# A change to a kernel

A Trainium2 kernel in raw Bass. Each change is traced through the code before it is run; then its result is given, and at the end why.

## The inputs

From the reference program:

~~~python
D_MODEL = 1024
BATCH = 1
SEQ = 512
DEPTH = 2
DEC_BATCH = 1
DEC_SEQ = 32
PAST_LEN = 128
CHUNK = 64
Q_BLOCK = 128
N_A_LAYERS = DEPTH // 2
N_B_LAYERS = DEPTH - N_A_LAYERS
SB_HEAD_DIM = 64
SB_HEADS = D_MODEL // SB_HEAD_DIM
SB_WIDTH = SB_HEADS * SB_HEAD_DIM
MLA_NOPE = 128
MLA_ROPE = 64
MLA_V = 128
MLA_QK = MLA_NOPE + MLA_ROPE
MLA_HEADS = D_MODEL // MLA_V
MLA_WIDTH = MLA_HEADS * MLA_V
KV_LORA = D_MODEL // 2
Q_LORA = D_MODEL // 2
ROPE_THETA = 10000.0
EPS = 1e-6
NEG_BIG = -1e30
kernel_name = "sb_mla_yoco_stream_step"
_drawn_inputs = setup_inputs
def setup_inputs(seed: int = 0) -> dict:
    key = jax.random.key(seed)
    ks = iter(jax.random.split(key, 32))
    def nrm(shape, scale=1.0):
        return jax.random.normal(next(ks), shape, jnp.float32) * scale
    def gain(shape):
        return 1.0 + 0.1 * nrm(shape)
    d = D_MODEL
    return {
        "x_prompt": nrm((BATCH, SEQ, d)),
        "x_sample": nrm((DEC_BATCH, DEC_SEQ, d)),
        "cache_sb_k": nrm((N_A_LAYERS, DEC_BATCH, PAST_LEN, SB_HEADS, SB_HEAD_DIM)),
        "cache_sb_v": nrm((N_A_LAYERS, DEC_BATCH, PAST_LEN, SB_HEADS, SB_HEAD_DIM)),
        "cache_mla_latent": nrm((DEC_BATCH, PAST_LEN, KV_LORA)),
        "cache_mla_kpe": nrm((DEC_BATCH, PAST_LEN, MLA_ROPE)),
        "g_pre_a": gain((N_A_LAYERS, d)),
        "w_in_a": nrm((N_A_LAYERS, d, 4 * SB_WIDTH), d ** -0.5),
        "g_q_a": gain((N_A_LAYERS, SB_HEAD_DIM)),
        "g_k_a": gain((N_A_LAYERS, SB_HEAD_DIM)),
        "w_o_a": nrm((N_A_LAYERS, SB_WIDTH, d), SB_WIDTH ** -0.5),
        "g_kv": gain((d,)),
        "w_kv_a": nrm((d, KV_LORA + MLA_ROPE), d ** -0.5),
        "g_kv_a": gain((KV_LORA,)),
        "g_kpe": gain((MLA_ROPE,)),
        "w_kv_b": nrm((KV_LORA, MLA_HEADS * (MLA_NOPE + MLA_V)), KV_LORA ** -0.5),
        "g_knope": gain((MLA_NOPE,)),
        "g_pre_b": gain((N_B_LAYERS, d)),
        "w_in_b": nrm((N_B_LAYERS, d, Q_LORA + MLA_WIDTH), d ** -0.5),
        "g_qa": gain((N_B_LAYERS, Q_LORA)),
        "w_q_b": nrm((N_B_LAYERS, Q_LORA, MLA_HEADS * MLA_QK), Q_LORA ** -0.5),
        "g_qn": gain((N_B_LAYERS, MLA_NOPE)),
        "g_qp": gain((N_B_LAYERS, MLA_ROPE)),
        "w_o_b": nrm((N_B_LAYERS, MLA_WIDTH, d), MLA_WIDTH ** -0.5),
        "g_final": gain((d,)),
    }
def setup_inputs(seed=0):
    import zlib
    import numpy as np
    out = dict(_drawn_inputs(seed))
    spreads = {}
    factors = {'g_q_a': 3.416, 'g_knope': 8.0, 'g_pre_b': 5.516, 'g_qa': 8.0, 'g_qn': 8.0, 'g_qp': 8.0}
    for name, (base, spread) in spreads.items():
        noise = np.random.default_rng([zlib.crc32(name.encode()), seed]).standard_normal(out[name].shape)
        drawn = base * np.exp(spread * noise) if base else spread * noise
        out[name] = __import__('jax').numpy.asarray(drawn.astype(out[name].dtype))
    for name, factor in factors.items():
        out[name] = (out[name] * factor).astype(out[name].dtype)
    return out
~~~

## The kernel

This version passes the check below. Parts that the changes do not touch are left out, as marked.

~~~python
from contextlib import ExitStack
import numpy as np
import concourse.bass as bass
from concourse import mybir
F32 = mybir.dt.float32
F32R = mybir.dt.float32r
BF16 = mybir.dt.bfloat16
ALU = mybir.AluOpType
ACT = mybir.ActivationFunctionType
AX = mybir.AxisListType
P = 128
D = 1024
KD = D // P
SEQ, SMP, PAST = 512, 32, 128
NT = SEQ // P
TT = NT + 1
TOK = SEQ + SMP
# ... lines 18 to 20 left out
HD = 64
# ... lines 22 to 25 left out
NH = 8
MP = NH // 2
NOPE, ROPE, VD = 128, 64, 128
# ... lines 29 to 32 left out
LT = TT + 1
KEYS = TOK + PAST
SKEY = SMP + PAST
EPS = 1e-6
BIG = -1e30
G_OA, G_LAT, G_KPE, G_QA, G_GATE, G_D, G_OB = NP, NP + 2, NP + 3, NP + 4, NP + 5, NP + 7, NP + 7 + MP
LA = 320
LB = KV + ROPE - LA
# ... lines 41 to 46 left out
UNIT_A = [None] + [(h, i) for i in reversed(range(NT)) for h in range(2)]
OA = 1 + NT
CA = NT + 2
# ... lines 50 to 72 stand in the diff
ORDER = [NT] + list(range(NT))
UNIT_D = [None] + [(h, i) for h in range(2) for i in reversed(range(NT))]
CHUNKS = [("B", NT)] + [(w, t) for t in range(NT) for w in "QK"] + [("K", TT)]
CD = len(CHUNKS)
CHUNK_D = {s: n for n, s in enumerate(CHUNKS)}
TURN = {"B": "Z", "Q": "X", "K": "Y"}
SQ, SK = NT + 1, NT + 1
def chunk(n):
    return CHUNKS[n]
# ... lines 82 to 88 stand in the diff
         ("S", 2), ("T", 1), turn(1), chunk(3), ("S", 3), ("T", 2), turn(2), ("W", 1), ("V", 1), chunk(4), ("S", 4),
         ("T", 3), chunk(5), turn(3), ("T", 4), ("W", 2), ("S", 5), ("V", 2), turn(4), chunk(6), ("T", 5), ("S", 6),
# ... lines 91 to 97 stand in the diff
FILL_D = []
for _j in range(CD):
    FILL_D.append(chunk(_j))
    if _j:
        FILL_D.append(("N", _j - 1))
    if _j > 2:
        FILL_D.append(turn(_j - 3))
    if _j in (2, 4, 6, 8):
        FILL_D.append(("V", _j // 2 - 1))
    if _j in (5, 7, 8, 9):
        FILL_D.append(("W", (5, 7, 8, 9).index(_j)))
FILL_D += [("N", CD - 1), turn(CD - 3), turn(CD - 2)]
LAST_D = [("P", TT),
          ("S", 0), ("R", 0), ("H", 0), ("S", 1), ("R", 1), ("H", 1), ("T", 0), ("S", 2), ("R", 2),
          ("E", 0), ("H", 2), ("T", 1), ("O", 0), ("S", 3), ("R", 3), ("E", 1), ("H", 3), ("T", 2), ("U", 0),
          ("S", 4), ("R", 4), ("E", 2), ("F", 0), ("H", 4), ("T", 3), ("S", 5), ("R", 5), ("E", 3),
# ... lines 114 to 119 stand in the diff
        return 0, 512
    if G_LAT <= g <= G_GATE + 1:
# ... lines 122 to 129 stand in the diff
    pos = np.zeros(TT * P, np.float32)
    pos[:SEQ] = np.arange(SEQ)
    pos[SEQ:TOK] = PAST + np.arange(SMP)
# ... lines 133 to 135 left out
def build(nc, a, out, scratch):
# ... lines 137 to 152 left out
    with ExitStack() as ctx:
        base = (nc.sbuf_base + 63) // 64 * 64
        arena = nc.sbuf_usable_end - base
        at = [0]
# ... lines 157 to 166 left out
        def alias(name, shape, off, dt=F32):
            return place(name, shape, dt, off)
        ident = keep("ident", [P, P])
# ... lines 170 to 172 left out
        g_qk = keep("g_qk", [P, 2, 2, HD])
# ... lines 174 to 176 left out
        g_kp = keep("g_kp", [P, ROPE])
# ... lines 178 to 180 left out
        cos_t = keep("cos_t", [P, TT, ROPE // 2])
        sin_t = keep("sin_t", [P, TT, ROPE])
        hs, o = alias("hs", [P, KD, SMP], o_rope)
        g_s, _ = alias("g_s", [P, 2, HD], o)
# ... lines 185 to 188 left out
        sq_pe = keep("sq_pe", [P, ROPE])
        o_pe = at[0]
# ... lines 191 to 196 stand in the diff
        row_ss = keep("row_ss", [P, 3, TT])
        row_ms = keep("row_ms", [P, 3, TT])
# ... lines 199 to 212 left out
        gt_f = alias("gt_f", [P, KD * TOK], o_gt)[0]
        x_in, _ = alias("x_in", [P, TT, D], o_gt)
# ... lines 215 to 218 left out
        smpn, o = alias("smpn", [P, 2, P], o)
# ... lines 220 to 224 left out
        vc, o = alias("vc", [P, 2, P], o)
        kct, o = alias("kct", [P, 2, SKEY], o)
        sgate, o = alias("sgate", [P, 2, TOK], o)
# ... lines 228 to 230 left out
        wts, o = alias("wts", [P, 2, 2 * SMP], o)
# ... lines 232 to 248 left out
        kpet, o_d = alias("kpet", [P, SKEY], o)
# ... lines 250 to 265 left out
        q2n, o = alias("q2n", [P, 2, 2, TOK], o_ht)
        q2s, o = alias("q2s", [P, 2, SMP], o)
        k2t, o = alias("k2t", [P, 2, 2, KEYS], o)
# ... lines 269 to 274 left out
        v2, o = alias("v2", [P, 2, 2, LT, P], o_d)
# ... lines 276 to 288 left out
        same = alias("same", [P, P], top - 512)[0]
# ... lines 290 to 292 left out
        bank = [ctx.enter_context(nc.psum_tensor(f"bank{b}", [P, 512], F32)) for b in range(8)]
        XTB = [(bank[4], bank[5]), (bank[2], bank[3])]
        LAB, QAB = [bank[2], bank[0], bank[1]], [bank[1], bank[0]]
        PRJ, SCR, TRB, OUT, XB = bank[0:2], bank[2:4], bank[4:6], bank[6], bank[7]
        def sem(name):
            return ctx.enter_context(nc.semaphore(name))
# ... lines 299 to 307 left out
        s_normed = sem("s_normed")
        s_kout = sem("s_kout")
# ... lines 310 to 315 stand in the diff
        s_x2sum = sem("s_x2sum")
        s_x2out = sem("s_x2out")
# ... lines 318 to 380 left out
        s_score2 = sem("s_score2")
        s_scaled = sem("s_scaled")
# ... lines 383 to 388 stand in the diff
        s_ysum = sem("s_ysum")
        s_row_ss = sem("s_row_ss")
# ... lines 391 to 401 left out
        s_same = sem("s_same")
# ... lines 403 to 438 left out
        def sample_gated(k):
            c = k * TOK + SEQ
            return gt_f[:, bass.ds(c, SMP)]
# ... lines 442 to 456 left out
        def _(sp):
# ... lines 458 to 485 left out
            def load_late(g, js=range(PIECES)):
# ... lines 487 to 500 left out
                elif g < G_OB + 2:
                    if g == G_OB:
                        sp.wait_ge(s_proj2, CD * (MP - 1) + 1)
                    load_cols(g, w_ob, (g - G_OB) * 512, 512)
            def cache_pair(q, par):
                sp.dma_start(kc[:, par, :], ck[:, bass.ds(q * P, P)]).then_inc(s_kcd[par], 16)
                sp.dma_start(vc[:, par, :], cv[:, bass.ds(q * P, P)]).then_inc(s_vcd[par], 16)
# ... lines 508 to 537 left out
            def outputs(q, par):
# ... lines 539 to 544 left out
                sp.dma_start(ko_s[:, cols], smpn[SMP:2 * SMP, par, :]).then_inc(s_sout[par], 16)
                sp.dma_start(vo_s[:, cols], smpn[2 * SMP:3 * SMP, par, :]).then_inc(s_sout[par], 16)
            def step(p, par):
# ... lines 548 to 552 left out
                if not (isinstance(p, int) and (p + 2 >= NP or p < 0)):
                    sp.wait_ge(s_av, OA * p + 1)
# ... lines 555 to 589 left out
            for h in range(2):
                sp.dma_start(kpe[:, TT, h * ROPE:(h + 1) * ROPE], a["cache_mla_kpe"][0]).then_inc(s_latc, 16)
            load_late(G_QA)
            for i, t in enumerate(ORDER):
# ... lines 594 to 599 left out
                sp.dma_start(ko_[0, r0:r0 + n, :], kpe[0:n, t, 0:ROPE]).then_inc(s_latout, 16)
            for g in range(G_GATE, G_OB + 1):
                load_late(g)
            sp.wait_ge(s_proj2, CD * MP)
            sp.dma_start(g_fin[:, :], a["g_final"].rearrange("(a n) -> a n", a=1).to_broadcast([P, D])).then_inc(s_gfin, 16)
# ... lines 605 to 610 left out
            sp.wait_ge(s_score2, UA * MP)
# ... lines 612 to 625 left out
        def _(pe):
# ... lines 627 to 635 left out
            def sample_k(k):
                for j in range(4):
                    mm = pe.matmul(XB[j * SMP:(j + 1) * SMP, 0:P], hs[:, k, :],
                                   raw[:, k * 512 + j * P:k * 512 + (j + 1) * P], start=(k == 0), stop=(k == KD - 1),
                                   skip_group_check=True)
# ... lines 641 to 682 left out
            def xpose_a(q, par, t):
                if t == NT:
                    pe.wait_ge(s_smp_n, q + 1)
                    pe.wait_ge(s_xev, XA * q + t)
                    pe.transpose(XB[:, 0:P], smpn[:, par, :], ident[:, :]).then_inc(s_xpose, 1)
# ... lines 688 to 698 left out
            def xpose_cache(q, par):
                pe.wait_ge(s_kcd[par], 8 * (q - par) + 16)
                pe.wait_ge(s_xev, XA * q + TT)
                pe.transpose(XB[:, 0:P], kc[:, par, :], ident[:, :]).then_inc(s_xpose, 1)
# ... lines 703 to 708 left out
            def score_a(p, par, k):
                i = NT - 1 - k
                pe.wait_ge(s_stay, UA * p + 2 * k + 1)
                for h in range(2):
                    u = 1 + 2 * k + h
                    r = slice(h * HD, (h + 1) * HD)
                    pe.matmul(SCR[(par + u) % 2][:, 0:(i + 1) * P], qkt[r, par, 0, i * P:(i + 1) * P],
                              qkt[r, par, 1, 0:(i + 1) * P], start=True, stop=True).then_inc(s_score, 1)
            def turn_a(p, par, u):
# ... lines 718 to 722 left out
                for j, o in enumerate(offs):
                    mm = pe.transpose(TRB[ub][:, j * P:(j + 1) * P], wgt[:, ub, o:o + P], ident[:, :])
                mm.then_inc(s_tr, 1)
            def out_a(p, par, o):
                if begun(OA * p + o):
                    pe.wait_ge(s_odone, OA * p + o)
# ... lines 729 to 741 stand in the diff
                    pe.wait_ge(s_act_c, CA * p + NT)
                for j in range(i + 1):
                    for h in range(2):
# ... lines 745 to 750 stand in the diff
                st = [acol(gt[m], k, t) for m in range(2)]
                mv = [wcol(G_OA + nh, m, k, 0, 512, 512) for m in range(2)]
# ... lines 753 to 763 left out
            def residual_sample(nh):
# ... lines 765 to 767 left out
                for k in range(KD):
                    if k % 2 == 0:
                        pe.wait_ge(s_raw[k // 2], raw_count(G_OA + nh))
                    for j in range(4):
                        mm = pe.matmul(bank[2][j * SMP:(j + 1) * SMP, nh * P:(nh + 1) * P], sample_gated(k),
                                       raw[:, k * 512 + j * P:k * 512 + (j + 1) * P], start=(k == 0), stop=(k == KD - 1),
                                       skip_group_check=True)
                mm.then_inc(s_res_smp, 1)
            def step_a(p, par, att=True, ahead=True):
                for what, n in START_A if not att else PE_A if ahead else PE_Z:
# ... lines 778 to 781 left out
                    elif what in AHEAD:
                        q, qpar = p + 1, 1 - par
                        if what == "C":
                            proj_a(q, qpar, n)
                            if not att and n + 3 < NT:
                                turn_x(n + 3)
                        elif what == "M" and not (isinstance(q, int) and q + 1 >= NP):
                            sample_a(q + 1, q, MX)
                        elif what == "G":
                            gate_a(q, qpar, n)
                        elif what == "X":
# ... lines 793 to 795 left out
                    elif att:
                        if what == "S":
                            score_s(p, par)
                        elif what == "D":
                            score_a(p, par, n)
                        elif what == "T":
# ... lines 802 to 807 stand in the diff
                pe.wait_ge(s_xn, i + 1)
                for j in range(2):
                    if begun(2 * (i - 2) + j + 1):
                        pe.wait_ge(s_xt_lo, 2 * (i - 2) + j + 1)
                    for k in range(KD // 2):
                        K = j * KD // 2 + k
                        mm = pe.transpose(XTB[i % 2][j][:, k * P:k * P + n], x_in[0:n, t, K * P:(K + 1) * P],
                                          ident[0:n, 0:n])
# ... lines 816 to 818 left out
            pe.transpose(XB[:, 0:3 * KD], g_rows[:, :], ident[0:3 * KD, 0:3 * KD]).then_inc(s_gcol_t, 1)
# ... lines 820 to 839 left out
            def turn_x2(i):
                t = ORDER[i]
                pe.wait_ge(s_xn, TT + i + 1)
                for j in range(2):
# ... lines 844 to 846 left out
                    if t == NT:
                        pe.transpose(b[:, 0:P], xn[:, NT, j * P:(j + 1) * P], ident[:, :]).then_inc(s_ct, 1)
# ... lines 849 to 862 left out
            for t in range(NT):
# ... lines 864 to 870 left out
                if t == 0:
                    pe.wait_ge(s_same, 8)
# ... lines 873 to 898 left out
            def lat_turn(i):
# ... lines 900 to 913 left out
                pe.transpose(bank[5][:, 0:P], kpe[:, t, :], ident[:, :]).then_inc(s_latx, 1)
# ... lines 915 to 1007 left out
            def turn_qk(q, what, t):
                c = CHUNK_D[{"Z": "B", "X": "Q", "Y": "K"}[what], t]
                if what == "Z":
# ... lines 1011 to 1015 left out
                    pe.transpose(XB[:, P:P + SMP], qn2[0:SMP, 1, P:2 * P], ident[0:SMP, 0:SMP]).then_inc(s_xp2, 1)
                    return
                if what == "X":
# ... lines 1019 to 1024 left out
                src, n = (qn2, 4) if what == "X" else (kn2, 2)
                for m in range(n):
                    mm = pe.transpose(XB[:, m * P:(m + 1) * P], src[:, t % 2, m * P:(m + 1) * P], ident[:, :])
                mm.then_inc(s_xp2, 1)
            def score_d(p, par, u):
                ub = (par + u) % 2
                if begun(UA * p + u - 1):
                    pe.wait_ge(s_expd, UA * p + u - 1)
                if u == 0:
                    pe.wait_ge(s_xev2, CD * (p + 1))
# ... lines 1035 to 1045 stand in the diff
                pe.matmul(b[:, 0:(i + 1) * P], q2n[:, par, h, i * P:(i + 1) * P], k2t[:, par, h, 0:(i + 1) * P],
                          start=True, stop=False)
                for key in (krh, krl):
                    pe.matmul(b[:, 0:(i + 1) * P], qr[par][:, h, i * P:(i + 1) * P], key[:, 0:(i + 1) * P],
                              start=False, stop=key is krl)
                pe.matmul(b[:, i * P:(i + 1) * P], ident_b[:, :], chunk_mask[:, :], start=False, stop=True,
                          skip_group_check=True).then_inc(s_score2, 1)
            def turn_d(p, par, u):
# ... lines 1054 to 1058 left out
                for j, o in enumerate(offs):
                    mm = pe.transpose(TRB[ub][:, j * P:(j + 1) * P], prob[:, ub, o:o + P], ident[:, :])
                mm.then_inc(s_tr2, 1)
            def out_d(p, par, o):
                if begun(3 * p + o):
                    pe.wait_ge(s_od2, 3 * p + o)
                pe.wait_ge(s_wtev2, UA * p + (1 if o == 0 else 1 + NT * o))
                if o == 0:
                    pe.wait_ge(s_act2, CD * (p + 1))
# ... lines 1068 to 1080 stand in the diff
                    pe.wait_ge(s_go_hi, k + 1)
                    pe.wait_ge(s_go_lo, k + 1)
                if t == 0 and nh == 0:
                    piece(G_OB)(k)
                if t == 0 and nh == 0 and k == 0:
                    pe.wait_ge(s_act2, CD * MP)
                    pe.wait_ge(s_dve2, CD * MP)
# ... lines 1088 to 1093 left out
            def last_sample(nh):
                for j in range(PIECES):
                    pe.wait_ge(s_raw[j], raw_count(G_OB + nh))
                pe.wait_ge(s_xev2, CD * MP)
                pe.wait_ge(s_od2, 3 * (MP - 1) + 1)
                for k in range(KD):
                    for j in range(4):
                        mm = pe.matmul(XB[j * SMP:(j + 1) * SMP, nh * P:(nh + 1) * P], sg[:, k, SEQ:TOK],
                                       raw[:, k * 512 + j * P:k * 512 + (j + 1) * P], start=(k == 0), stop=(k == KD - 1),
                                       skip_group_check=True)
                mm.then_inc(s_ys_prod, 1)
            def step_d(p, par, att=True, ahead=True):
                for what, n in order_d(p, PE_D):
# ... lines 1107 to 1117 left out
                    elif att:
                        if what == "P":
                            turn_qk(p, "Y", n)
                        elif what in "EF":
                            last_product("EF".index(what), 0, n)
                        elif what == "U":
                            last_sample(0)
                        elif what == "S":
                            score_d(p, par, n)
                        elif what == "T":
# ... lines 1128 to 1133 stand in the diff
            pe.wait_ge(s_dve_c, CA * NP + 2 * NH)
            for p in range(MP):
                step_d(p, p % 2, ahead=p + 1 < MP)
            pe.wait_ge(s_expd, UA * MP)
# ... lines 1138 to 1147 left out
            for t in range(NT):
# ... lines 1149 to 1152 left out
                if t == 0:
                    pe.wait_ge(s_same, 8)
# ... lines 1155 to 1187 left out
        def _(act):
            def split_piece(g, j, slot, cols):
                n = cols // PIECES
                act.wait_ge(s_raw[j], raw_count(g))
                if gain_row(g):
                    for hi, _, w, scale in row_tiles(g, j, slot, cols):
                        last = nc.scalar.activation(hi, w, ACT.Copy, scale=scale)
                    last.then_inc(s_hi, 1)
# ... lines 1196 to 1204 left out
            def square_x(t):
                n = P if t < NT else SMP
                act.wait_ge(s_x_in[t], 16)
                if begun(XSEQ.index(t)):
                    act.wait_ge(s_row_ss, XSEQ.index(t))
# ... lines 1210 to 1234 left out
            def chunk_a(q, par, c):
# ... lines 1236 to 1243 left out
                if c == 0:
                    if begun(OA * (q - 1)):
                        act.wait_ge(s_av, OA * (q - 1))
# ... lines 1247 to 1255 left out
            def sample_a(g, par):
# ... lines 1257 to 1259 left out
                if begun(OA * (g - 2) + 1):
                    act.wait_ge(s_av, OA * (g - 2) + 1)
# ... lines 1262 to 1265 left out
                nc.scalar.activation(smpn[2 * SMP:P, par, :], XB[2 * SMP:P, 0:P], ACT.Copy).then_inc(s_smp_e, 1)
            def xev_a(q, par, t):
                act.wait_ge(s_xpose, XA * q + t + 1)
                if t == NT:
# ... lines 1270 to 1276 left out
                    nc.scalar.activation(sgate[:, par, SEQ:TOK], XB[:, 3 * SMP:P], ACT.Copy).then_inc(s_xev, 1)
# ... lines 1278 to 1291 left out
            def wtev_a(p, par, u):
                ub = (par + u) % 2
                act.wait_ge(s_tr, UA * p + u + 1)
                if u == 0:
                    if begun(OA * (p - 1) + 1):
                        act.wait_ge(s_av, OA * (p - 1) + 1)
# ... lines 1298 to 1302 left out
                if h == 0:
                    used = OA * p + NT - i - 1 - (1 if i >= 2 else 0)
                    if begun(used):
                        act.wait_ge(s_av, used)
# ... lines 1307 to 1459 left out
            def chunk_d(q, par, what, t):
# ... lines 1461 to 1465 left out
                if what == "B":
# ... lines 1467 to 1469 left out
                    for h in range(2):
                        r = slice(P + h * ROPE, P + (h + 1) * ROPE)
                        last = nc.scalar.activation(sqd[0:SMP, r], b[0:SMP, r], ACT.Square,
                                                    accum_out=ssq[0:SMP, c % 2, 2 + h:3 + h])
                    last.then_inc(s_act2, 1)
# ... lines 1475 to 1481 left out
                if t == 0:
                    if begun(3 * (q - 1)):
                        act.wait_ge(s_av2, 3 * (q - 1))
                nc.scalar.activation(v2[:, par, :, t, :], kv[:, :, 1, :], ACT.Copy).then_inc(s_act2, 1)
            def xev_d(q, par, what, t):
                c = CHUNK_D[{"Z": "B", "X": "Q", "Y": "K"}[what], t]
                act.wait_ge(s_xp2, CD * q + c + 1)
                if what == "Z":
# ... lines 1490 to 1492 left out
                    nc.scalar.activation(q2s[:, par, :], XB[:, P:P + SMP], ACT.Copy).then_inc(s_xev2, 1)
# ... lines 1494 to 1516 left out
            def wtev_d(p, par, u):
                ub = (par + u) % 2
                act.wait_ge(s_tr2, UA * p + u + 1)
                if u == 0:
                    if begun(3 * p - 2):
                        act.wait_ge(s_av2, 3 * p - 2)
# ... lines 1523 to 1527 left out
                if i == NT - 1:
                    if begun(3 * p + 2 * h):
                        act.wait_ge(s_av2, 3 * p + 2 * h)
# ... lines 1531 to 1535 left out
            def step_d(p, par, att=True, ahead=True):
                for what, n in order_d(p, ACT_D):
# ... lines 1538 to 1552 left out
                    elif att:
# ... lines 1554 to 1557 left out
                        elif what == "H":
                            act.wait_ge(s_proj2, CD * MP)
                            act.wait_ge(s_od2, 3 * (MP - 1) + (2 if n == KD - 2 else 0))
# ... lines 1561 to 1567 left out
            act.wait_ge(s_od2, 3 * MP)
# ... lines 1569 to 1590 left out
        def _(pool):
# ... lines 1592 to 1613 left out
            nc.gpsimd.memset(ident[:, :], 0.0).then_inc(s_pad, 1)
# ... lines 1615 to 1617 left out
            nc.gpsimd.memset(ht[0][:, KD * TOK:FLAT].bitcast(F32), 0.0).then_inc(s_pad, 1)
            nc.gpsimd.memset(ht[1][:, KD * TOK:FLAT].bitcast(F32), 0.0).then_inc(s_pad, 1)
            nc.gpsimd.memset(wgt[:, :, :], 0.0).then_inc(s_pad, 1)
            nc.gpsimd.memset(qs[:, :, :], 0.0).then_inc(s_pad, 1)
            nc.gpsimd.memset(smpn[:, :, :], 0.0).then_inc(s_pad, 1)
# ... lines 1623 to 1627 left out
            nc.gpsimd.tensor_copy(ident_b[:, :], ident[:, :]).then_inc(s_masks, 1)
# ... lines 1629 to 1641 left out
            nc.gpsimd.memset(chunk_mask[0:HD, HD:P], BIG).then_inc(s_masks, 1)
# ... lines 1643 to 1671 left out
            nc.gpsimd.memset(same[:, :], 0.0).then_inc(s_same, 1)
            for i in range(7):
                pool.wait_ge(s_same, i + 1)
                nc.gpsimd.affine_select(out=same[:, :], in_=same[:, :], compare_op=ALU.not_equal, fill=1.0,
                                        base=(i - 3) * SMP, pattern=[[-1, P]], channel_multiplier=1).then_inc(s_same, 1)
# ... lines 1677 to 1706 left out
            nc.gpsimd.memset(prob[:, 0, 0:SKEY], 0.0).then_inc(s_zeros_d, 1)
# ... lines 1708 to 1747 left out
        def _(dve):
            v = nc.vector
            def norm_x(t):
                n = P if t < NT else SMP
                dve.wait_ge(s_row_r, XSEQ.index(t) + 1)
# ... lines 1753 to 1768 left out
            def split_piece(g, j, slot, cols):
# ... lines 1770 to 1772 left out
                if gain_row(g):
                    for hi, lo, w, scale in row_tiles(g, j, slot, cols):
                        last = v.scalar_tensor_tensor(out=lo, in0=w, scalar=scale, in1=hi.bitcast(F32), op0=ALU.mult,
                                                      op1=ALU.subtract)
                    last.then_inc(s_lo, 1)
# ... lines 1778 to 1800 left out
            v.tensor_scalar(g_qk[:, 0, :, :], g_qk[:, 0, :, :], HD ** -0.5, None, ALU.mult).then_inc(s_gscale, 1)
            v.tensor_scalar(g_q[:, :], g_q[:, :], QK ** -0.5, None, ALU.mult).then_inc(s_gscale, 1)
            v.tensor_scalar(g_s[0:SMP, :, :], g_s[0:SMP, :, :], HD ** -0.5, None, ALU.mult).then_inc(s_gscale, 1)
# ... lines 1804 to 1808 left out
            def sums_a(q, par, c):
# ... lines 1810 to 1816 left out
                v.tensor_scalar(msq[:, sl, :], ssq[:, sl, :], 1.0 / HD, EPS, ALU.mult, ALU.add).then_inc(s_mean, 1)
            def scale_a(q, par, c):
# ... lines 1819 to 1828 left out
                v.tensor_tensor(both.rearrange("p (a d) -> p a d", a=4),
                                b[:, 0:2 * P].rearrange("p (a d) -> p a d", a=4),
                                rstd[:, sl, :].unsqueeze(2).to_broadcast([P, 4, HD]), ALU.mult).then_inc(s_dve_c, 1)
# ... lines 1832 to 1839 left out
            def gate_sample(q, par):
                dve.wait_ge(s_xev, XA * q + TT)
                v.tensor_tensor(sgate[:, par, SEQ:TOK], sgate[:, par, SEQ:TOK], sigm_s[:, :], ALU.mult).then_inc(s_sgs, 1)
            def sample_sums(g):
# ... lines 1844 to 1848 left out
                v.tensor_scalar(msq_s[r, :], ssq_s[r, :], 1.0 / HD, EPS, ALU.mult, ALU.add).then_inc(s_smp_ms, 1)
            def sample_norm(g, par):
# ... lines 1851 to 1856 left out
                for h in range(2):
                    last = v.scalar_tensor_tensor(out=smpn[r, par, h * HD:(h + 1) * HD], in0=smpr[r, h * HD:(h + 1) * HD],
                                                  scalar=rstd_s[r, h:h + 1], in1=g_s[r, h, :], op0=ALU.mult, op1=ALU.mult)
                last.then_inc(s_smp_n, 1)
            def weight_a(p, par, u):
                ub = (par + u) % 2
                dve.wait_ge(s_stay, UA * p + u + 1)
                r, n = (2 * SMP, SKEY) if u == 0 else (P, (UNIT_A[u][1] + 1) * P)
# ... lines 1865 to 1868 left out
                dve.wait_ge(s_left, UA * p + u + 1)
                if begun(UA * p + u - 1):
# ... lines 1871 to 1876 stand in the diff
                    if begun(p):
                        dve.wait_ge(s_ghi, p)
                    if begun(p):
# ... lines 1880 to 1886 stand in the diff
                v.tensor_tensor(gated[:, c], OUT[:, c], sgate[:, par, c], ALU.mult).then_inc(s_odone, 1)
            def step_a(p, par, att=True, ahead=True):
                for what, n in START_A if not att else DVE_A if ahead else DVE_Z:
                    if what == "C" and ahead:
                        if not att and n + 3 < NT:
                            x_lo(n + 3)
                        if not att and n == 0:
                            sample_sums(0)
                        sums_a(p + 1, 1 - par, n)
                    elif what == "N" and ahead:
                        scale_a(p + 1, 1 - par, n)
                        if not att and n == 0:
                            sample_norm(0, 0)
                    elif what == "M" and ahead and not (isinstance(p, int) and p + 2 >= NP):
                        sample_sums(p + 2)
                    elif what == "V" and ahead and not (isinstance(p, int) and p + 2 >= NP):
                        sample_norm(p + 2, par)
                    elif what == "G" and ahead:
                        gate_a(p + 1, 1 - par, n)
                    elif what == "E" and ahead:
                        gate_sample(p + 1, 1 - par)
                    elif what == "W":
# ... lines 1909 to 1912 left out
                    elif what == "H" and att:
                        out_lo(p)
                    elif what == "S" and att:
                        weight_a(p, par, 0)
                    elif what == "D" and att:
                        weight_a(p, par, 1 + 2 * n)
# ... lines 1919 to 1924 stand in the diff
            with dve.Fori(0, 2) as i:
                step_a(2 * i + 1, 1)
# ... lines 1927 to 1930 left out
            def add_x(t, nh):
                c = slice(nh * 512, (nh + 1) * 512)
# ... lines 1933 to 2057 left out
            def sums_d(q, par, what, t):
# ... lines 2059 to 2069 left out
                if what == "Q":
# ... lines 2071 to 2073 left out
                    v.tensor_reduce(ssq[:, sl, 2:4], by_head[:, :, NOPE:QK], AX.X, ALU.add).then_inc(s_sum2, 1)
# ... lines 2075 to 2083 left out
            def sample_norm_d(q, par, sl, b):
# ... lines 2085 to 2088 left out
                for h in range(2):
                    last = v.scalar_tensor_tensor(out=pe_tmp2[r, 0, h * ROPE:(h + 1) * ROPE],
# ... lines 2091 to 2093 left out
                last.then_inc(s_rope2, 1)
                v.scalar_tensor_tensor(out=qn2[:, 1, 0:P], in0=b[:, 0:P], scalar=rstd[:, sl, 0:1], in1=g_heads[:, :],
                                       op0=ALU.mult, op1=ALU.mult)
                for h in range(2):
                    last = v.tensor_copy(v2[r, par, h, NT, :], b[(h + 1) * SMP:(h + 2) * SMP, P:2 * P])
                last.then_inc(s_dve2, 1)
# ... lines 2100 to 2105 left out
                v.tensor_tensor(pe_tmp2[r, 2, :].rearrange("p (h s d) -> p h s d", h=2, s=2), swapped,
                                sin_t[r, NT, :].rearrange("p (s d) -> p s d", s=2).unsqueeze(1)
                                .to_broadcast([SMP, 2, 2, ROPE // 2]), ALU.mult).then_inc(s_rope2, 1)
                dve.wait_ge(s_rope2, n3 + 3)
                v.tensor_tensor(qn2[r, 1, P:2 * P], pe_tmp2[r, 1, :], pe_tmp2[r, 2, :], ALU.add).then_inc(s_nrm2, 1)
            def norm_d(q, par, what, t):
# ... lines 2112 to 2124 left out
                if what == "K":
                    for h in range(2):
                        last = v.scalar_tensor_tensor(out=kn2[:, t % 2, h * NOPE:(h + 1) * NOPE],
                                                      in0=b[:, h * 256:h * 256 + NOPE], scalar=rstd[:, sl, h:h + 1],
                                                      in1=g_kn[:, :], op0=ALU.mult, op1=ALU.mult)
                    last.then_inc(s_dve2, 1)
# ... lines 2131 to 2137 left out
                for h in range(2):
                    last = v.scalar_tensor_tensor(out=pe_tmp2[:, 0, h * ROPE:(h + 1) * ROPE],
                                                  in0=b[:, h * QK + NOPE:(h + 1) * QK], scalar=rstd[:, sl, 2 + h:3 + h],
                                                  in1=g_q[:, NOPE:QK], op0=ALU.mult, op1=ALU.mult)
                last.then_inc(s_rope2, 1)
                for h in range(2):
                    last = v.scalar_tensor_tensor(out=qn2[:, t % 2, h * NOPE:(h + 1) * NOPE],
                                                  in0=b[:, h * QK:h * QK + NOPE], scalar=rstd[:, sl, h:h + 1],
                                                  in1=g_q[:, 0:NOPE], op0=ALU.mult, op1=ALU.mult)
                last.then_inc(s_dve2, 1)
# ... lines 2148 to 2153 left out
                v.tensor_tensor(pe_tmp2[:, 2, :].rearrange("p (h s d) -> p h s d", h=2, s=2), swapped,
                                sin_t[:, t, :].rearrange("p (s d) -> p s d", s=2).unsqueeze(1)
                                .to_broadcast([P, 2, 2, ROPE // 2]), ALU.mult).then_inc(s_rope2, 1)
                dve.wait_ge(s_rope2, n3 + 3)
                v.tensor_tensor(pe_tmp2[:, 0, :], pe_tmp2[:, 1, :], pe_tmp2[:, 2, :], ALU.add).then_inc(s_nrm2, 1)
            def rows_d(par, u):
                ub = (par + u) % 2
                return (ub, 2 * SMP, SKEY) if u == 0 else (ub, P, (UNIT_D[u][1] + 1) * P)
            def max_d(p, par, u):
                ub, r, n = rows_d(par, u)
                dve.wait_ge(s_score2, UA * p + u + 1)
                v.tensor_reduce(neg_max[0:r, ub:ub + 1], SCR[ub][0:r, 0:n], AX.X, ALU.max,
                                negate=True).then_inc(s_negmax, 1)
            def scale_d(p, par, u):
                ub, r, n = rows_d(par, u)
                dve.wait_ge(s_expd, UA * p + u + 1)
                v.reciprocal(p_inv[0:r, ub:ub + 1], p_sum[0:r, ub:ub + 1]).then_inc(s_inv, 1)
# ... lines 2171 to 2181 stand in the diff
                v.tensor_tensor(head, OUT[:, 0:SEQ], head, ALU.mult).then_inc(s_od2, 1)
            def gated_lo(K):
                c = slice(K * SEQ, (K + 1) * SEQ)
# ... lines 2185 to 2191 stand in the diff
                            sem, count = last_reader_d(p)
                            dve.wait_ge(sem, count)
                        split_piece(g, n, g % 2, COLS[g])
                    elif what in "BQK" and ahead:
                        sums_d(p + 1, 1 - par, what, n)
                    elif what == "N" and ahead:
                        norm_d(p + 1, 1 - par, *CHUNKS[n])
                    elif what == "S" and att:
                        max_d(p, par, n)
                    elif what == "R" and att:
                        scale_d(p, par, n)
                    elif what == "H":
# ... lines 2204 to 2209 stand in the diff
                step_d(p, p % 2, ahead=p + 1 < MP)
            gated_lo(KD - 1)
            for j in range(1, PIECES):
                split_piece(G_OB + 1, j, (G_OB + 1) % 2, COLS[G_OB + 1])
            def add_y(t, nh):
                c = slice(nh * 512, (nh + 1) * 512)
                dve.wait_ge(s_yprod, 2 * NT + NT * nh + t + 1)
                v.tensor_tensor(x2e[:, t, c], bank[t][:, :], x2e[:, t, c], ALU.add).then_inc(s_ysum, 1)
            def scale_y(t, nh):
                c = slice(nh * 512, (nh + 1) * 512)
# ... lines 2220 to 2240 left out
            v.tensor_scalar(smp_ms[:, :], XB[:, 2 * P:2 * P + 1], 1.0 / D, EPS, ALU.mult, ALU.add).then_inc(s_ys_ms, 1)
            norm_y(0)
            dve.wait_ge(s_ys_r, 1)
            for nh in range(2):
                last = v.scalar_tensor_tensor(out=ys[:, nh, :], in0=ys[:, nh, :], scalar=smp_r[:, 0:1],
                                              in1=g_ys[:, nh, :], op0=ALU.mult, op1=ALU.mult)
            last.then_inc(s_ys_n, 1)
# ... lines 2248 to 2268 left out
~~~

## The check

Each version is built for the chip and then run in the instruction-level simulator with its race detector on. The run must end, and the outputs must be finite and agree with the reference within bounds. A version can fail by a data race, a semaphore race, a deadlock, NaN or inf, wrong values, a read of memory that it has not written, or a refusal by the build. The simulator fills memory that was never written with NaN and refuses most reads of bytes that still belong to an earlier tile.

## Change 1, to the kernel above

~~~diff
--- before.py
+++ after.py
@@ -50,23 +50,23 @@
 XA = TT + 1
 XSEQ = [NT] + list(range(NT))
 PE_A = [("C", 0), ("S", 0), ("C", 1), ("D", 0), ("X", 0), ("C", 2), ("X", 1), ("T", 0), ("D", 1), ("T", 1), ("O", 0),
-        ("C", 3), ("T", 2), ("M", 0), ("D", 2), ("O", 1), ("T", 3), ("X", 2), ("T", 4), ("D", 3), ("X", 3), ("G", 0),
+        ("C", 3), ("F", 0), ("T", 2), ("M", 0), ("D", 2), ("O", 1), ("T", 3), ("X", 2), ("T", 4), ("D", 3), ("X", 3), ("G", 0),
         ("X", 4), ("T", 5), ("T", 6), ("O", 2), ("Z", 0), ("T", 7), ("T", 8), ("O", 3), ("G", 1), ("O", 4)]
 ACT_A = [("W", 0), ("C", 0), ("W", 1), ("S", 0), ("C", 1), ("X", 0), ("W", 2), ("D", 0), ("T", 0), ("X", 1), ("C", 2),
          ("D", 1), ("T", 1), ("T", 2), ("C", 3), ("M", 0), ("D", 2), ("X", 2), ("T", 3), ("X", 3), ("D", 3), ("T", 4),
          ("G", 0), ("X", 4), ("T", 5), ("T", 6), ("T", 7), ("T", 8), ("W", 3), ("G", 1), ("Z", 0), ("H", 0)]
-DVE_A = [("C", 0), ("N", 0), ("C", 1), ("S", 0), ("N", 1), ("D", 0), ("O", 0), ("C", 2), ("W", 0), ("D", 1), ("C", 3),
-         ("N", 2), ("M", 0), ("N", 3), ("O", 1), ("D", 2), ("D", 3), ("O", 2), ("G", 0), ("O", 3), ("E", 0), ("W", 1), ("V", 0),
+DVE_A = [("C", 0), ("N", 0), ("C", 1), ("S", 0), ("N", 1), ("D", 0), ("F", 0), ("C", 2), ("W", 0), ("D", 1), ("C", 3),
+         ("O", 0), ("N", 2), ("M", 0), ("N", 3), ("O", 1), ("D", 2), ("D", 3), ("O", 2), ("G", 0), ("O", 3), ("E", 0), ("W", 1), ("V", 0),
          ("W", 2), ("W", 3), ("G", 1), ("O", 4), ("H", 0)]
 START_A = [("C", 0), ("N", 0), ("C", 1), ("N", 1), ("W", 0), ("X", 0), ("C", 2), ("N", 2), ("W", 1), ("X", 1), ("C", 3),
            ("N", 3), ("W", 2), ("M", 0), ("X", 2), ("G", 0), ("X", 3), ("W", 3), ("V", 0), ("X", 4), ("G", 1), ("Z", 0), ("E", 0)]
-PE_Z = [("S", 0), ("D", 0), ("R", 0), ("D", 1), ("T", 0), ("R", 1), ("T", 1), ("O", 0), ("R", 2), ("T", 2), ("D", 2),
+PE_Z = [("S", 0), ("D", 0), ("R", 0), ("D", 1), ("T", 0), ("R", 1), ("T", 1), ("O", 0), ("R", 2), ("T", 2), ("D", 2), ("F", 0),
         ("R", 3), ("O", 1), ("T", 3), ("R", 4), ("T", 4), ("D", 3), ("R", 5), ("O", 2), ("T", 5), ("R", 6), ("T", 6),
         ("R", 7), ("O", 3), ("R", 8), ("T", 7), ("R", 9), ("T", 8), ("R", 10), ("O", 4)]
 PE_Z += [("J", 0)] + [("R", r) for r in range(11, 3 * (KD - 1))]
 ACT_Z = [("S", 0), ("D", 0), ("T", 0), ("D", 1), ("T", 1), ("T", 2), ("D", 2), ("T", 3), ("T", 4), ("D", 3), ("T", 5),
          ("T", 6), ("T", 7), ("T", 8), ("H", 0), ("W", 0), ("W", 1)]
-DVE_Z = [("S", 0), ("D", 0), ("D", 1), ("O", 0), ("D", 2), ("O", 1), ("D", 3), ("O", 2), ("O", 3), ("O", 4), ("H", 0),
+DVE_Z = [("S", 0), ("D", 0), ("D", 1), ("F", 0), ("O", 0), ("D", 2), ("O", 1), ("D", 3), ("O", 2), ("O", 3), ("O", 4), ("H", 0),
          ("W", 0), ("W", 1)]
 RES_BANK = [0, 1, 7, 3, 0, 1, 3, 1]
 RES_FREE = {NT: 1, NT + 1: 2, NT + 2: 4, NT + 3: 6}
@@ -82,7 +82,7 @@
 def turn(n):
     return TURN[CHUNKS[n][0]], CHUNKS[n][1]
 PE_D = [chunk(0), ("P", TT), chunk(1), ("S", 0), ("S", 1), turn(0), chunk(2), ("T", 0), ("S", 2),
-        ("T", 1), turn(1), chunk(3), ("O", 0), ("S", 3), ("T", 2), turn(2), chunk(4), ("S", 4), ("T", 3),
+        ("T", 1), turn(1), chunk(3), ("O", 0), ("S", 3), ("T", 2), turn(2), ("A", 0), chunk(4), ("S", 4), ("T", 3),
         chunk(5), turn(3), ("T", 4), ("S", 5), ("O", 1), turn(4), chunk(6), ("S", 6), ("T", 5), turn(5), chunk(7), ("S", 7),
         ("T", 6), turn(6), ("S", 8), chunk(8), ("T", 7), ("T", 8), turn(7), chunk(9), turn(8), ("O", 2)]
 ACT_D = [chunk(0), ("P", TT), chunk(1), ("S", 0), turn(0), ("S", 1), chunk(2), ("T", 0), ("V", 0), ("W", 0),
@@ -91,7 +91,7 @@
          turn(5), chunk(7), ("T", 6), ("S", 7), turn(6), ("S", 8), ("W", 3), ("V", 3), chunk(8), ("T", 7), ("T", 8),
          turn(7), chunk(9), turn(8)]
 DVE_D = [chunk(0), ("N", 0), ("S", 0), chunk(1), ("R", 0), ("S", 1), ("N", 1), ("R", 1), chunk(2), ("S", 2), ("N", 2),
-         ("W", 0), ("R", 2), chunk(3), ("O", 0), ("S", 3), ("N", 3), ("R", 3), chunk(4), ("S", 4), ("N", 4), ("R", 4),
+         ("W", 0), ("R", 2), chunk(3), ("A", 0), ("S", 3), ("N", 3), ("R", 3), ("O", 0), chunk(4), ("S", 4), ("N", 4), ("R", 4),
          ("W", 1), chunk(5), ("S", 5), ("N", 5), ("R", 5), ("O", 1), ("W", 2), chunk(6), ("S", 6), ("N", 6), ("R", 6),
          chunk(7), ("S", 7), ("S", 8), ("N", 7), ("R", 7), ("R", 8), chunk(8), ("N", 8), ("W", 3), chunk(9), ("N", 9),
          ("O", 2)]
@@ -114,6 +114,9 @@
           ("F", 1), ("H", 5), ("T", 4), ("S", 6), ("R", 6), ("O", 1), ("E", 4), ("T", 5), ("S", 7),
           ("R", 7), ("E", 5), ("F", 2), ("T", 6), ("S", 8), ("R", 8), ("F", 3), ("T", 7), ("H", 6), ("F", 4),
           ("F", 5), ("T", 8), ("W", 0), ("E", 6), ("F", 6), ("O", 2)]
+LAST_V = [w if w != ("O", 0) else ("A", 0) for w in LAST_D]
+LAST_V.insert(LAST_V.index(("H", 3)), ("O", 0))
+LAST_D.insert(LAST_D.index(("H", 3)), ("A", 0))
 MX = sum(w == "X" for w, _ in PE_A[:PE_A.index(("M", 0))])
 def gain_row(g):
     if not isinstance(g, int) or g < NP:
@@ -122,8 +125,8 @@
         return (1, LA) if g == G_LAT else (1, LB) if g == G_KPE else (2, 512)
     return None
 AHEAD = {"C", "M", "G", "X", "Z", "Q", "K", "Y", "N", "B", "V"}
-def order_d(p, step):
-    return FILL_D if p < 0 else step if p + 1 < MP else LAST_D
+def order_d(p, step, last=LAST_D):
+    return FILL_D if p < 0 else step if p + 1 < MP else last
 def rope_tables():
     half = ROPE // 2
     inv = np.float32(10000.0) ** (-np.arange(half, dtype=np.float32) / np.float32(half))
@@ -191,6 +194,7 @@
         pe_tmp = keep("pe_tmp", [P, 3, ROPE])
         g_heads = alias("g_heads", [P, NOPE], o_pe + 4 * ROPE)[0]
         wts2 = alias("wts2", [P, 2, 2 * SMP], o_pe - 4 * ROPE)[0]
+        parts2 = alias("parts2", [P, VD], o_pe - 4 * ROPE)[0]
         ssq = keep("ssq", [P, 2, 4])
         msq = keep("msq", [P, 2, 4])
         rstd = keep("rstd", [P, 2, 4])
@@ -310,6 +314,8 @@
         s_act_c = sem("s_act_c")
         s_vout = [sem(f"s_vout{i}") for i in range(2)]
         s_av = sem("s_av")
+        s_av_parts = sem("s_av_parts")
+        s_av_copy = sem("s_av_copy")
         s_glo = sem("s_glo")
         s_x2d = [sem(f"s_x2d{i}") for i in range(TT)]
         s_rows_g = sem("s_rows_g")
@@ -383,6 +389,8 @@
         s_wtev2 = sem("s_wtev2")
         s_tr2 = sem("s_tr2")
         s_av2 = sem("s_av2")
+        s_av2_parts = sem("s_av2_parts")
+        s_av2_copy = sem("s_av2_copy")
         s_zeros_e = sem("s_zeros_e")
         s_go_hi = sem("s_go_hi")
         s_go_lo = sem("s_go_lo")
@@ -729,13 +737,14 @@
                 pe.wait_ge(s_wtev, UA * p + 2 * o + 1)
                 if o == 0:
                     pe.wait_ge(s_vcd[par], 8 * (p - par) + 16)
+                    own = slice(2 * SMP, 3 * SMP)
                     for h in range(2):
-                        r = slice(h * HD, (h + 1) * HD)
-                        c = slice(h * SMP, (h + 1) * SMP)
-                        pe.matmul(OUT[r, 0:SMP], vc[:, par, r], wts[:, 0, c], start=True, stop=False)
-                        mm = pe.matmul(OUT[r, 0:SMP], smpn[2 * SMP:3 * SMP, par, r], wts[2 * SMP:3 * SMP, 1, c],
-                                       start=False, stop=True)
-                    mm.then_inc(s_av, 1)
+                        r, c = slice(h * HD, (h + 1) * HD), slice(h * SMP, (h + 1) * SMP)
+                        pe.matmul(OUT[2 * h * SMP:(2 * h + 1) * SMP, 0:HD], wts[:, 0, c], vc[:, par, r],
+                                  start=True, stop=True, skip_group_check=True)
+                        mm = pe.matmul(OUT[(2 * h + 1) * SMP:(2 * h + 2) * SMP, 0:HD], wts[own, 1, c], smpn[own, par, r],
+                                       start=True, stop=True, skip_group_check=True)
+                    mm.then_inc(s_av_parts, 1)
                     return
                 i = NT - o
                 if o == 1:
@@ -745,6 +754,14 @@
                         r = slice(h * HD, (h + 1) * HD)
                         mm = pe.matmul(OUT[r, i * P:(i + 1) * P], vtok[:, par, j, r], wt[:, i % 2, j, h, :],
                                        start=(j == 0), stop=(j == i))
+                mm.then_inc(s_av, 1)
+            def fold_a(p, par):
+                pe.wait_ge(s_av_copy, p + 1)
+                for j in range(2):
+                    for h in range(2):
+                        r = slice(h * HD, (h + 1) * HD)
+                        mm = pe.matmul(OUT[r, HD:HD + SMP], wts[:, 0, :], ident[:, (2 * h + j) * SMP:(2 * h + j + 1) * SMP],
+                                       start=(j == 0), stop=(j == 1), skip_group_check=True)
                 mm.then_inc(s_av, 1)
             def residual_k(n, k):
                 t, nh = n % NT, n // NT
@@ -802,6 +819,8 @@
                             turn_a(p, par, n)
                         elif what == "O":
                             out_a(p, par, n)
+                        elif what == "F":
+                            fold_a(p, par)
             def turn_x(t):
                 n = P if t < NT else SMP
                 i = XSEQ.index(t)
@@ -1035,11 +1054,12 @@
                 b = SCR[ub]
                 if u == 0:
                     for h in range(2):
-                        r, o = slice(h * ROPE, (h + 1) * ROPE), slice(h * SMP, (h + 1) * SMP)
-                        pe.matmul(b[o, 0:SKEY], q2n[:, par, h, SEQ:TOK], k2t[:, par, h, SEQ:KEYS],
-                                  start=True, stop=False)
-                        mm = pe.matmul(b[o, 0:SKEY], q2s[r, par, :], kpet[r, :],
-                                       start=False, stop=True)
+                        pe.matmul(b[h * SMP:(h + 1) * SMP, 0:SKEY], q2n[:, par, h, SEQ:TOK], k2t[:, par, h, SEQ:KEYS],
+                                  start=True, stop=False, skip_group_check=True)
+                    for h in range(2):
+                        r = slice(h * ROPE, (h + 1) * ROPE)
+                        mm = pe.matmul(b[h * SMP:(h + 1) * SMP, 0:SKEY], q2s[r, par, :], kpet[r, :],
+                                       start=False, stop=True, skip_group_check=True)
                     mm.then_inc(s_score2, 1)
                     return
                 h, i = UNIT_D[u]
@@ -1068,13 +1088,22 @@
                     pe.wait_ge(s_dve2, CD * p + 1)
                     for h in range(2):
                         c = slice(h * SMP, (h + 1) * SMP)
-                        pe.matmul(OUT[:, c], v2[0:SMP, par, h, NT, :], wts2[0:SMP, 0, c], start=True, stop=False)
-                        mm = pe.matmul(OUT[:, c], v2[:, par, h, TT, :], wts2[:, 1, c], start=False, stop=True)
-                    mm.then_inc(s_av2, 1)
+                        pe.matmul(OUT[2 * h * SMP:(2 * h + 1) * SMP, 0:VD], wts2[0:SMP, 0, c], v2[0:SMP, par, h, NT, :],
+                                  start=True, stop=True, skip_group_check=True)
+                        mm = pe.matmul(OUT[(2 * h + 1) * SMP:(2 * h + 2) * SMP, 0:VD], wts2[:, 1, c], v2[:, par, h, TT, :],
+                                       start=True, stop=True, skip_group_check=True)
+                    mm.then_inc(s_av2_parts, 1)
                     return
                 for j in range(NT):
                     mm = pe.matmul(OUT[:, j * P:SEQ], v2[:, par, o - 1, j, :], wt2[:, j, j * P:SEQ],
                                    start=(j == 0), stop=(j == NT - 1))
+                mm.then_inc(s_av2, 1)
+            def fold_d(p):
+                pe.wait_ge(s_av2_copy, p + 1)
+                for j in range(2):
+                    mm = pe.matmul(OUT[:, VD:VD + 2 * SMP], parts2[:, :],
+                                   ident[:, :].rearrange("p (h j c) -> p h j c", h=2, j=2)[:, :, j, :],
+                                   start=(j == 0), stop=(j == 1))
                 mm.then_inc(s_av2, 1)
             def last_product(t, nh, k):
                 if nh == 0:
@@ -1128,6 +1157,8 @@
                             turn_d(p, par, n)
                         elif what == "O":
                             out_d(p, par, n)
+                        elif what == "A":
+                            fold_d(p)
             step_d(-1, 1, att=False)
             pe.wait_ge(s_zeros_d, 1)
             pe.wait_ge(s_masks, 7)
@@ -1871,6 +1902,9 @@
                     dve.wait_ge(s_tr, UA * p + u - 1)
                 v.tensor_tensor(wgt[0:r, ub, 0:n], left[0:r, ub, SEQ - n + 1:SEQ + 1], left[0:r, ub, SEQ - n:SEQ],
                                 ALU.subtract).then_inc(s_wgt, 1)
+            def parts_a(p):
+                dve.wait_ge(s_av_parts, p + 1)
+                v.tensor_scalar(wts[:, 0, :], OUT[:, 0:HD], 1.0, None, ALU.mult).then_inc(s_av_copy, 1)
             def gate_out(p, par, o):
                 dve.wait_ge(s_av, OA * p + o + 1)
                 if o == 0:
@@ -1880,7 +1914,7 @@
                         dve.wait_ge(s_glo, p)
                 if o == 0:
                     dve.wait_ge(s_sgs, p + 1)
-                    v.tensor_tensor(sample_gated(p), OUT[:, 0:SMP], sgate[:, par, SEQ:TOK],
+                    v.tensor_tensor(sample_gated(p), OUT[:, HD:HD + SMP], sgate[:, par, SEQ:TOK],
                                     ALU.mult).then_inc(s_odone, 1)
                     return
                 c = slice((NT - o) * P, (NT - o + 1) * P)
@@ -1919,6 +1953,8 @@
                         weight_a(p, par, 2 + 2 * n)
                     elif what == "O" and att:
                         gate_out(p, par, n)
+                    elif what == "F" and att:
+                        parts_a(p)
             step_a(-1, 1, att=False)
             dve.wait_ge(s_masks, 6)
             step_a(0, 0)
@@ -2171,11 +2207,14 @@
                 dve.wait_ge(s_inv, UA * p + u + 1)
                 v.tensor_scalar(prob[0:r, ub, 0:n], prob[0:r, ub, 0:n], p_inv[0:r, ub:ub + 1], None,
                                 ALU.mult).then_inc(s_scaled, 1)
+            def parts_d(p):
+                dve.wait_ge(s_av2_parts, p + 1)
+                v.tensor_scalar(parts2[:, :], OUT[:, 0:VD], 1.0, None, ALU.mult).then_inc(s_av2_copy, 1)
             def gate_out_d(p, o):
                 dve.wait_ge(s_av2, 3 * p + o + 1)
                 if o == 0:
                     heads = sg[:, 2 * p:2 * p + 2, SEQ:TOK]
-                    v.tensor_tensor(heads, OUT[:, 0:2 * SMP].rearrange("p (h c) -> p h c", h=2), heads,
+                    v.tensor_tensor(heads, OUT[:, VD:VD + 2 * SMP].rearrange("p (h c) -> p h c", h=2), heads,
                                     ALU.mult).then_inc(s_od2, 1)
                     return
                 head = sg[:, 2 * p + o - 1, 0:SEQ]
@@ -2185,7 +2224,7 @@
                 dve.wait_ge(s_go_hi, K + 1)
                 v.tensor_tensor(glo[:, c], sg[:, K, 0:SEQ], ghi[:, c].bitcast(F32), ALU.subtract).then_inc(s_go_lo, 1)
             def step_d(p, par, att=True, ahead=True):
-                for what, n in order_d(p, DVE_D):
+                for what, n in order_d(p, DVE_D, LAST_V):
                     if what == "W":
                         g = p + G_D + 2
                         if n == 0:
@@ -2204,6 +2243,8 @@
                         gated_lo(n)
                     elif what == "O" and att:
                         gate_out_d(p, n)
+                    elif what == "A" and att:
+                        parts_d(p)
             dve.wait_ge(s_lo, PIECES * (G_D + 1))
             step_d(-1, 1, att=False)
             for p in range(MP):
~~~

### Trace

1. Hunks in order.
 - Order lists: `("F", 0)` enters PE_A, PE_Z, DVE_A and DVE_Z, and DVE_A's `("O", 0)` moves after `("C", 3)`.
 - `("A", 0)` enters PE_D and DVE_D, and DVE_D's `("O", 0)` moves after `("R", 3)`.
 - LAST_V is new, LAST_D gains `("A", 0)`, and `order_d` gains `last`.
 - `parts2` [P, 128] is placed at wts2's offset. Four semaphores are new.
 - `out_a` o=0 and the new `fold_a`: bank 6 (OUT), wts, vc, smpn, ident. `step_a` dispatches F.
 - `score_d` u=0: matmul order. `out_d` o=0 and the new `fold_d`: bank 6, wts2, v2, parts2, ident.
 - DVE: `parts_a` and `parts_d`, the gate reads move to columns HD.. and VD.., and there is new dispatch.

2. Values of phase A. For h=0 the partials go to OUT rows 0:32 (cache) and 32:64 (own), and for h=1 to 64:96 and 96:128, each [32, 64]: weights stationary, values moving. `wts[own, 1, c]` and `smpn[own, par, r]` both start at partition 64. `parts_a` copies OUT[:, 0:64] into wts[:, 0, :], which is [P, 2*SMP] = [P, 64]. `fold_a` gives out[d, c] = parts[(2h+j)*32 + c, d], summed over j, on rows h*64 to h*64+63. That is head h's output with feature on the partition, the layout sgate already has. The result is right, in columns 64:96, which `gate_out` now reads.

3. Accumulation bits in bank 6. In `fold_a` the order is (j0,h0), (j0,h1), (j1,h0), (j1,h1). Does h1's start wipe h0's bits? The Trainium skill's PSUM page confines a clear to the bank and the 32-partition quadrants written. h0 owns quadrants 0 and 1, and h1 owns 2 and 3, so each j=1 matmul adds to its own sum. The partials each have a quadrant of their own and never accumulate. All 128 rows of columns 0:64 are written before the copy, and all rows of 64:96 before the gate.

4. Who touches bank 6 between parts and fold? PE_A has only C3 there, and PE_Z has R2, T2, D2. SCR is banks 2-3 and TRB is 4-5. RES_BANK holds 0, 1, 7, 3. None is 6. `parts_a` waits s_av_parts and the fold waits s_av_copy. O1 waits `s_odone` at 5p+1, the o=0 gate, and the next pair's O0 waits 5p+5. No PE write can meet a DVE read of the bank.

5. wts lifetime. `parts_a` overwrites weights that the partial matmuls read; s_av_parts is on the last of them, and matmuls complete in program order. The next ACT write, `wtev_a` u=0, waits `s_av` at 5(p-1)+1, now incremented by the fold, the last reader. The count per pair is still 1+4 = 5. The vc load and the smpn waits use 5p+1-type counts, which come later than the reads they guard. The first increment of a pair is the fold, since F precedes O1 in PE_A and PE_Z. Closed.

6. Deadlock in PE_A/DVE_A. DVE F0 stands where O0 stood, so it waits on PE O0 as before. PE C3 lies between O0 and F0 and needs chunk 1 consumed; DVE N1 precedes F0. DVE D1 includes weight u=4, waiting `s_tr` >= 9p+3, so PE T2; T2 follows PE F0, which needs only DVE F0, earlier than D1. DVE C3 needs PE C3, before PE F0. DVE O0 then needs F0. PE O1 needs DVE O0, which follows C3. ACT M0 waiting `s_av` 5p+1 needs PE F0, which precedes PE M0. No cycle.

7. PE_Z/DVE_Z. DVE D1 (u=4) needs T2; PE has O0, R2, T2, D2, F0. T2 comes before F0, so DVE reaches F0. PE D2 waits `s_stay` at 9p+5, that is ACT D1, listed before ACT T1, T2. DVE O0 follows the fold, and PE O1 follows that gate. "F" is not in AHEAD, so the `elif att` branch is reached unless the left-out lines 778-781 take it; nothing printed uses F there. START_A has no F, so waits p+1 match one increment per pair, p = 0 to 7.

8. Phase D values. `out_d` puts rows 0:32 h0 own, 32:64 h0 cache, 64:96 h1 own, 96:128 h1 cache, each [32, 128]. Operand partitions match: `wts2[0:SMP, 0, c]` with `v2[0:SMP, par, h, NT, :]`. `fold_d` picks ident columns (h, j, c) = h*64 + j*32 + c, giving the sum over j of parts2[(2h+j)*32+c, d] at column 128 + h*32 + c. The gate reads 128:192 split by h. Correct. The moving operand is [P, 2, 32] and the output [P, 64], 64 elements each. Whether the builder wants equal shapes is not shown; the instruction itself takes strided free patterns.

9. parts2 bytes. wts2 is 2*64*4 = 512 bytes; parts2 is 128*4 = 512 at the same offset, and g_heads starts 512 bytes further, at o_pe + 256. No overlap with g_heads. parts2 is fully written before its read. wts2 is read in rows 0:32 of plane 0 and all of plane 1, by names and rows the matmuls already read. ACT's next write waits `s_av2` at 3p-2 = 3(p-1)+1, now the fold. The DVE write follows ACT's through s_wtev2, PE and s_av2_parts. Ordered.

10. `score_d` u=0. Starts for rows 0:32 and 32:64 come first, then the two rope terms. They lie in separate quadrants, so each add finds its own bits set. The two rope matmuls are now neighbours from row tiles 0:64 and 64:128 in one bank. The PSUM page quotes a vendor caution against different row tiles in one bank at once, while its measured failures are in one bank and one quadrant. These outputs are in different quadrants, so the measured case is not met; a small doubt stays.

11. DVE_D/PE_D deadlock. DVE: A0, S3, N3, R3, O0. PE: O0, S3, T2, turn2, A0, chunk4. S3 and R3 need PE S3 and ACT S3; ACT lists S3 before T2 and turn2. PE T2 needs DVE R2, done; turn2 needs N2, done. So PE reaches A0, DVE O0 follows, then chunk4's sums after PE chunk4. Between O0 and A0 nothing writes bank 6: S uses SCR, T uses TRB, turn uses XB. O1 waits `s_od2` 3p+1.

12. Last pair. LAST_V is made before A is inserted in LAST_D: DVE sees A0, S3, R3, E1, O0, H3. PE sees O0, S3, E1, A0, T2, U0. E1 needs `s_go_hi` and `s_go_lo` at 2, from H1, earlier on both engines. U0 needs `s_od2` at 3(MP-1)+1, DVE O0, before H3. ACT walks LAST_D and meets A; its list already holds letters for other engines, and its left-out lines show no meaning for A. FILL_D has no A, so counts are one per pair.

13. Legality. The DVE copies have one PSUM input, write fp32 SBUF and start at partition 0. Outputs start at 0, 32, 64, 96 with 32 rows, or 0 and 64 with 64 rows. Four semaphores are added; the total cannot be formed from the print.

14. No certain fault was found. The riskiest new access is the DVE overwrite of wts and parts2; it closes on `s_av_copy`/`s_av2_copy` with the fold-owned `s_av`/`s_av2` increment before the next ACT write. Remaining doubts are the fold's 3-D moving operand and the neighbouring row tiles of step 10. The forecast is a pass.

Verdict before the run: it passes the check (chance of passing: 84 in 100).

### Result

The version passed the check. It also gave the right result on a Trainium2 chip.

## Why change 1 passed

A near version failed with a data race:

~~~text
PsumBankConflict: PSUM bank conflict (core 0): PE WRITE(bank6) and the earlier PE WRITE(bank6) both use PSUM bank 6, partitions 0-31, and nothing orders them: the earlier instruction is PE instruction #375 and engine PE is only synchronized with PE instructions through #350. PSUM collision: two Tensor Engine matmuls from different row tiles (stationary operands at SBUF partitions 0 and 32, tiling mode 32x64) write the same PSUM bank quadrant (partitions 0-63 and 0-63) without ordering. The PE array runs different row tiles of one tiling mode concurrently; on trn2 this is NRT error 1004 (PSUM_COLLISION) at 4 or more fp32 columns per matmul and silently wrong sums at 1-2 columns.
[cut]
~~~

From that version to this one:

~~~diff
--- before.py
+++ after.py
@@ -61,5 +61,5 @@
 START_A = [("C", 0), ("N", 0), ("C", 1), ("N", 1), ("W", 0), ("X", 0), ("C", 2), ("N", 2), ("W", 1), ("X", 1), ("C", 3),
            ("N", 3), ("W", 2), ("M", 0), ("X", 2), ("G", 0), ("X", 3), ("W", 3), ("V", 0), ("X", 4), ("G", 1), ("Z", 0), ("E", 0)]
-PE_Z = [("S", 0), ("D", 0), ("R", 0), ("D", 1), ("T", 0), ("R", 1), ("T", 1), ("O", 0), ("R", 2), ("F", 0), ("T", 2), ("D", 2),
+PE_Z = [("S", 0), ("D", 0), ("R", 0), ("D", 1), ("T", 0), ("R", 1), ("T", 1), ("O", 0), ("R", 2), ("T", 2), ("D", 2), ("F", 0),
         ("R", 3), ("O", 1), ("T", 3), ("R", 4), ("T", 4), ("D", 3), ("R", 5), ("O", 2), ("T", 5), ("R", 6), ("T", 6),
         ("R", 7), ("O", 3), ("R", 8), ("T", 7), ("R", 9), ("T", 8), ("R", 10), ("O", 4)]
@@ -760,6 +760,6 @@
                 for j in range(2):
                     for h in range(2):
-                        g = slice((2 * h + j) * SMP, (2 * h + j + 1) * SMP)
-                        mm = pe.matmul(OUT[h * HD:(h + 1) * HD, HD:HD + SMP], wts[g, 0, :], ident[g, g],
+                        r = slice(h * HD, (h + 1) * HD)
+                        mm = pe.matmul(OUT[r, HD:HD + SMP], wts[:, 0, :], ident[:, (2 * h + j) * SMP:(2 * h + j + 1) * SMP],
                                        start=(j == 0), stop=(j == 1), skip_group_check=True)
                 mm.then_inc(s_av, 1)
@@ -1101,9 +1101,8 @@
             def fold_d(p):
                 pe.wait_ge(s_av2_copy, p + 1)
-                if p == 0:
-                    pe.wait_ge(s_same, 8)
-                for h in range(2):
-                    r, c = slice(2 * h * SMP, (2 * h + 2) * SMP), slice(VD + h * SMP, VD + (h + 1) * SMP)
-                    mm = pe.matmul(OUT[:, c], parts2[r, :], same[r, 0:SMP], start=True, stop=True)
+                for j in range(2):
+                    mm = pe.matmul(OUT[:, VD:VD + 2 * SMP], parts2[:, :],
+                                   ident[:, :].rearrange("p (h j c) -> p h j c", h=2, j=2)[:, :, j, :],
+                                   start=(j == 0), stop=(j == 1))
                 mm.then_inc(s_av2, 1)
             def last_product(t, nh, k):
~~~

The easiest place to break is the fold. Two partials of one head must be added into the same rows of bank 6. `fold_a` does this with the full-height stationary `wts[:, 0, :]`, letting `ident[:, (2 * h + j) * SMP:(2 * h + j + 1) * SMP]` select the 32 rows. All four matmuls contract over 128 partitions, so none occupies a partial row tile. `fold_d` does the same with `parts2[:, :]`.

The near `fold_a` sliced the rows instead: `wts[g, 0, :]` with `ident[g, g]`. For h=0, j=0 and j=1 load from partitions 0 and 32, and both write `OUT[0:64]`. That matches the message's "SBUF partitions 0 and 32, tiling mode 32x64" and partitions 0-63, so it is the likely pair. The near `fold_d` also used two row tiles, partitions 0:64 and 64:128, writing all rows of bank 6; no run shows its own failure.

The deciding rule stands in the message and in the Trainium skill's PSUM page: different row tiles of one tiling mode must not write one bank quadrant unordered. The change's partials use distinct quadrants: 0:32, 32:64, 64:96, 96:128.

The trace in hindsight. The forecast was right. Steps 2, 3, 5 and 8 close layout, accumulation bits and buffer lifetime. No step decided the point that the near version broke: step 3 ordered the fold's matmuls but checked only the bits, and step 10 applied the row-tile rule only to `score_d`. Step 14 ranked the overwrite of wts and parts2 as riskiest, passing over the full-height contraction.
Step 13 is false: "or 0 and 64 with 64 rows" is given as the complete list, but `fold_d` writes `OUT[:, VD:VD + 2 * SMP]`, 128 rows from 0.
The result settles the doubts on the 3-D moving operand and on step 10's neighbouring row tiles, in simulator and on chip. Step 12's view of ACT meeting A, and step 7's dispatch of F, rested on left-out lines.

To carry over. When a change sums partials from different partition groups into one PSUM region, check each matmul's stationary start partition and height: unordered different row tiles of one tiling mode into one bank quadrant collide, while a full 128-partition contraction against selecting identity columns avoids partial row tiles.
